# A change to a kernel

A Trainium2 kernel in Tile. Each change is traced through the code before it is run; then its result is given, and at the end why.

## The inputs

From the reference program:

~~~python
D_MODEL = 2048
BATCH = 1
SEQ = 512
DEPTH = 2
D_MIX = D_MODEL
CONV_W = D_MIX // 4
CONV_K = 3
SB_HEADS = 8
SB_HD = 128
SB_W = SB_HEADS * SB_HD
SB_BLOCK = 128
GLA_HEADS = 4
GLA_W = D_MIX - CONV_W - SB_W
GLA_DV = GLA_W // GLA_HEADS
GLA_DK = GLA_DV // 2
GLA_LR = 16
GLA_TAU = 16.0
GLA_CHUNK = 64
EPS = 1e-6
IN_SPLITS = (CONV_W,) * 4 + (SB_W,) * 4 + (GLA_HEADS * GLA_DK,) * 2 + (GLA_W,) * 2 + (GLA_LR,)
N_IN = sum(IN_SPLITS)
kernel_name = "hybrid_conv_stickbreak_gla_parallel"
_drawn_inputs = setup_inputs
def setup_inputs(seed: int = 0) -> dict:
    key = jax.random.key(seed)
    ks = jax.random.split(key, 12)
    f32 = jnp.float32
    n = lambda k, shape: jax.random.normal(k, shape, f32)
    x = n(ks[0], (BATCH, SEQ, D_MODEL))
    norm_g = 1.0 + 0.02 * n(ks[1], (DEPTH, D_MODEL))
    w_in = n(ks[2], (DEPTH, D_MODEL, N_IN)) * D_MODEL ** -0.5
    conv_w = n(ks[3], (DEPTH, CONV_K, CONV_W)) * CONV_K ** -0.5
    conv_b = 0.02 * n(ks[4], (DEPTH, CONV_W))
    sb_qn_g = 1.0 + 0.02 * n(ks[5], (DEPTH, SB_HD))
    sb_kn_g = 1.0 + 0.02 * n(ks[6], (DEPTH, SB_HD))
    gla_w_up = n(ks[7], (DEPTH, GLA_LR, GLA_HEADS * GLA_DK)) * GLA_LR ** -0.5
    gla_b_up = 0.02 * n(ks[8], (DEPTH, GLA_HEADS * GLA_DK))
    gla_on_g = 1.0 + 0.02 * n(ks[9], (DEPTH, GLA_DV))
    w_out = n(ks[10], (DEPTH, D_MIX, D_MODEL)) * (D_MIX ** -0.5) * 0.5
    return {"x": x, "norm_g": norm_g, "w_in": w_in, "conv_w": conv_w, "conv_b": conv_b,
            "sb_qn_g": sb_qn_g, "sb_kn_g": sb_kn_g, "gla_w_up": gla_w_up, "gla_b_up": gla_b_up,
            "gla_on_g": gla_on_g, "w_out": w_out}
def setup_inputs(seed=0):
    import zlib
    import numpy as np
    out = dict(_drawn_inputs(seed))
    spreads = {}
    factors = {'norm_g': 4.135,
     'conv_b': 26.472,
     'sb_qn_g': 35.278,
     'sb_kn_g': 35.661,
     'gla_b_up': 63.602,
     'gla_on_g': 64.0}
    for name, (base, spread) in spreads.items():
        noise = np.random.default_rng([zlib.crc32(name.encode()), seed]).standard_normal(out[name].shape)
        drawn = base * np.exp(spread * noise) if base else spread * noise
        out[name] = __import__('jax').numpy.asarray(drawn.astype(out[name].dtype))
    for name, factor in factors.items():
        out[name] = (out[name] * factor).astype(out[name].dtype)
    return out
~~~

## The kernel

This version passes the check below.

~~~python
import concourse.bass as bass
import concourse.tile as tile
from concourse import bass_isa, mybir
from concourse._compat import with_exitstack
F32 = mybir.dt.float32
F16 = mybir.dt.float16
BF16 = mybir.dt.bfloat16
I32 = mybir.dt.int32
U8 = mybir.dt.uint8
AF = mybir.ActivationFunctionType
ALU = mybir.AluOpType
AX = mybir.AxisListType
LNEXP = "natural_log_exp_and_others"
PSUM = bass.MemoryType.PSUM
DRAM = bass.MemoryType.DRAM
P = 128
EPS = 1e-6
TAU = 16.0
XBITS = 8.0
RED = bass_isa.ReduceOp
CV_H, CV_B, CV_C, CV_G = 0, 512, 1024, 1536
SB_Q, SB_K, SB_V, SB_G = 2048, 3072, 4096, 5120
GL_Q, GL_K, GL_V, GL_G, GL_LR = 6144, 6400, 6656, 7168, 7680
CHUNKS = ((((3, 0), (2, 512)), ((0, 0, 256), (1, 256, 256), (2, 512, 256), (3, 768, 128))),
          (((0, 0), (1, 128)), ((0, 0, 256), (1, 256, 128))))
@with_exitstack
def hybrid_trunk(ctx, tc, x, norm_g, w_in, conv_w, conv_b, sb_qn_g, sb_kn_g,
                 gla_w_up, gla_b_up, gla_on_g, w_out, out):
    nc = tc.nc
    V, S, G, T = nc.vector, nc.scalar, nc.gpsimd, nc.tensor
    depth, D = norm_g.shape
    seq = x.shape[1]
    KT = D // P
    NT = seq // P
    HK = KT // 2
    GW = 256
    LR = 16
    GX = GW + LR
    NG = D // GW
    const = ctx.enter_context(tc.tile_pool(name="const", bufs=1))
    stage = ctx.enter_context(tc.tile_pool(name="stage", bufs=3))
    wpool = ctx.enter_context(tc.tile_pool(name="wpool", bufs=3))
    big = ctx.enter_context(tc.tile_pool(name="big", bufs=4))
    work = ctx.enter_context(tc.tile_pool(name="work", bufs=2))
    small = ctx.enter_context(tc.tile_pool(name="small", bufs=2))
    psp = ctx.enter_context(tc.tile_pool(name="psp", bufs=3, space=PSUM))
    psz = ctx.enter_context(tc.tile_pool(name="psz", bufs=2, space=PSUM))
    psm = ctx.enter_context(tc.tile_pool(name="psm", bufs=1, space=PSUM))
    dram = ctx.enter_context(tc.tile_pool(name="dram", bufs=1, space=DRAM))
    uid = [0]
    def nm(s):
        uid[0] += 1
        return f"{s}_{uid[0]}"
    def sm(n, tag, bufs=None):
        return small.tile([P, n], F32, tag=tag, name=nm(tag), bufs=bufs)
    def wk(shape, tag, bufs=None, dt=F32):
        return work.tile(shape, dt, tag=tag, name=nm(tag), bufs=bufs)
    def newbig(tag, shape, dt):
        return big.tile(shape, dt, tag="big", name=nm(tag))
    def bank(pool, tag):
        return pool.tile([P, 512], F32, tag=tag, name=nm("ps" + tag))
    def bank2():
        return psz.tile([P, 2, 512], F32, tag="z", name=nm("psz"))
    S.preload_act_table_set(LNEXP)
    xin = x.rearrange("b s d -> (b s) d")
    xs = dram.tile([seq, D], F32, tag="xs", name="xs")
    xt = [newbig("x", [P, 2, D], F32) for _ in range(2)]
    def xload(t):
        nc.sync.dma_start(xt[t // 2][:, t % 2, :], xin[t * P:(t + 1) * P, :])
    grow = wk([4, D // 4], "e")
    nc.sync.dma_start(grow, norm_g[0].rearrange("(r c) -> r c", r=4))
    ngr = const.tile([P, depth, KT], F32, tag="ngr", name="ngr")
    S.dma_start(ngr, norm_g.rearrange("l (p k) -> p l k", k=KT))
    xload(0)
    ones = const.tile([P, 1], F32, tag="ones", name="ones")
    V.memset(ones, 1.0)
    epst = const.tile([P, 1], F32, tag="epst", name="epst")
    V.memset(epst, EPS)
    colno = wk([P, P], "gy", 1)
    V.tensor_tensor_scan(colno, ones.to_broadcast([P, P]), ones.to_broadcast([P, P]), -1.0, ALU.mult, ALU.add)
    parno = wk([P, 32], "raw", 1)
    V.transpose(parno, colno[:, :32])
    for q in range(1, 4):
        qs = slice(32 * q, 32 * q + 32)
        V.tensor_scalar(parno[qs], parno[qs], 32.0 * q, None, ALU.add)
    pno = parno[:, :1]
    ident = const.tile([P, P], F32, tag="ident", name="ident")
    V.tensor_scalar(ident, colno, pno, None, ALU.is_equal)
    LEV = [64, 32, 16, 8, 4, 2, 1, 0]
    masks = const.tile([P, len(LEV), P], U8, tag="masks", name="masks")
    def make_masks():
        bits = wk([P, 2, P], "e", dt=I32)
        V.tensor_copy(bits[:, 0, :], colno)
        V.tensor_copy(bits[:, 1, :], pno.to_broadcast([P, P]))
        V.tensor_tensor(bits[:, 0, :], bits[:, 0, :], bits[:, 1, :], ALU.bitwise_xor)
        far = bits[:, 1, :].bitcast(F32)
        V.tensor_copy(far, bits[:, 0, :])
        V.tensor_scalar(bits[:, 1, :], bits[:, 1, :], 0x7F800000, None, ALU.bitwise_and)
        for li, h in enumerate(LEV):
            V.tensor_scalar(masks[:, li, :], far, float(h), None, ALU.is_equal)
    avg = const.tile([P, P], F32, tag="avg", name="avg")
    G.memset(avg, 1.0 / P)
    lrT = const.tile([P, seq], F32, tag="lrT", name="lrT")
    G.memset(lrT, 0.0)
    wup = const.tile([P, depth, 256], F32, tag="wup", name="wup")
    G.memset(wup, 0.0)
    attd = const.tile([P, NT, 2, P], F32, tag="attd", name="attd")
    att16 = [const.tile([P, NT, 2, P], F16, tag=f"att{i}", name=f"att{i}") for i in range(2)]
    HT = P // 2
    src16 = [[const.tile([P, seq], F16, tag=f"src{b}{i}", name=f"src{b}{i}") for i in range(2)] for b in range(2)]
    tgt16 = [[const.tile([P, NT, 2, HT], F16, tag=f"tgt{b}{i}", name=f"tgt{b}{i}") for i in range(2)] for b in range(2)]
    G.memset(attd, 0.0)
    def gains(l):
        gb = [wk([P, D // 2], "g") for _ in range(2)]
        for h in range(2):
            S.dma_start(gb[h], norm_g[l, h * (D // 2):(h + 1) * (D // 2)].partition_broadcast(P))
        return gb
    NP = depth * (12 + 4 + 1 + 1 + 2 + 1)
    prow = wk([NP, P], "e")
    base = {}
    rows = []
    r = 0
    for nm_, ap, n in (
        ("cw", conv_w.rearrange("l j (k c) -> (l j k) c", c=P), depth * 12),
        ("cb", conv_b.rearrange("l (k c) -> (l k) c", c=P), depth * 4),
        ("qn", sb_qn_g, depth),
        ("kn", sb_kn_g, depth),
        ("bu", gla_b_up.rearrange("l (k c) -> (l k) c", c=P), depth * 2),
        ("on", gla_on_g, depth),
    ):
        rows.append((prow[r:r + n, :], ap))
        base[nm_] = r
        r += n
    rows.append((wup[:LR], gla_w_up.rearrange("l r c -> r l c")))
    par = const.tile([P, NP], F32, tag="par", name="par")
    def pcol(k, i):
        return par[:, base[k] + i:base[k] + i + 1]
    def allmax(src, n, tag):
        gm = sm(n, tag + "gm")
        G.partition_all_reduce(gm, src, P, RED.absmax)
        return gm
    def pow2(dst, m, lift, tag):
        c = sm(dst.shape[-1], tag + "pc")
        V.tensor_scalar(c, m, 2.0 ** -90, None, ALU.max)
        V.tensor_scalar(c.bitcast(I32), c.bitcast(I32), 0x7F800000, None, ALU.bitwise_and)
        V.tensor_scalar(dst, c, 2.0 ** lift, None, ALU.mult)
    def rsqrt(dst, src, scale, n, tag):
        r0 = sm(n, tag + "r0")
        S.activation(r0, src, AF.Ln, scale=scale, bias=epst)
        S.activation(r0, r0, AF.Exp, scale=-0.5)
        m = sm(n, tag + "rm")
        V.tensor_scalar(m, src, scale, EPS, ALU.mult, ALU.add)
        t = sm(n, tag + "rt")
        V.scalar_tensor_tensor(t, r0, -0.5, r0, ALU.mult, ALU.mult)
        V.tensor_tensor(t, t, m, ALU.mult)
        V.scalar_tensor_tensor(dst, t, 1.5, r0, ALU.add, ALU.mult)
    xun = const.tile([P, depth], F32, tag="xun", name="xun")
    kg = const.tile([P, depth], F32, tag="kg", name="kg")
    zun = const.tile([P, depth], F32, tag="zun", name="zun")
    nzun = const.tile([P, depth], F32, tag="nzun", name="nzun")
    nbu = const.tile([P, depth, 2], F32, tag="nbu", name="nbu")
    onmax = const.tile([P, depth], F32, tag="onmax", name="onmax")
    gmx = sm(depth, "gmx")
    V.tensor_reduce(gmx, ngr, AX.X, ALU.max, apply_absolute_value=True)
    gps = bank(psm, "m")
    T.transpose(gps[:depth, :P], gmx, ident)
    gtop = sm(depth + 1, "gtop")
    V.tensor_reduce(gtop[:depth, depth:], gps[:depth, :P], AX.X, ALU.max)
    V.tensor_scalar(gtop[:depth, :depth], ident[:depth, :depth], gtop[:depth, depth:], None, ALU.mult)
    T.matmul(gps[:, P:P + depth], ones[:depth].to_broadcast([depth, P]), gtop[:depth, :depth], start=True, stop=True)
    pow2(xun, gps[:, P:P + depth], -XBITS, "x")
    xsc = const.tile([P, depth], F32, tag="xsc", name="xsc")
    V.tensor_scalar(xsc.bitcast(I32), xun.bitcast(I32), -1.0, float(254 << 23), ALU.mult, ALU.add)
    gb = []
    sel = sm(4, "sel")[:4]
    V.tensor_scalar(sel, ident[:4, :4], xsc[:4, 0:1], None, ALU.mult)
    for h in range(2):
        ps = bank2()
        for i in range(2):
            r = 2 * h + i
            T.matmul(ps[:, i, :], sel[:, r:r + 1].to_broadcast([4, P]), grow, start=True, stop=True)
        gb.append(wk([P, D // 2], "g"))
        S.activation(gb[h], ps.rearrange("p a c -> p (a c)"), AF.Copy)
    identb = const.tile([P, P], BF16, tag="identb", name="identb")
    V.tensor_copy(identb, ident)
    negi = wk([P, P], "ga", dt=F16)
    V.tensor_scalar(negi, ident, -1.0, None, ALU.mult)
    cmask = const.tile([P, P], BF16, tag="cmask", name="cmask")
    V.tensor_scalar(cmask, colno, pno, -1e30, ALU.is_ge, ALU.mult)
    make_masks()
    for a in src16[0] + src16[1] + tgt16[0] + tgt16[1]:
        V.memset(a, 0.0)
    def layer_consts():
        pps = bank(psm, "m")
        T.transpose(pps[:, :NP], prow, ident[:NP, :NP])
        V.tensor_copy(par, pps[:, :NP])
        for l in range(depth):
            V.tensor_reduce(onmax[:, l:l + 1], pcol("on", l), AX.X, ALU.max, apply_absolute_value=True)
            V.tensor_scalar(onmax[:, l:l + 1], onmax[:, l:l + 1], float(P) ** 0.5, None, ALU.mult)
            gq = sm(2, "kg")
            V.scalar_tensor_tensor(gq[:, 0:1], pcol("qn", l), float(P) ** -0.5, pcol("kn", l), ALU.mult, ALU.mult)
            V.tensor_scalar(gq[:, 1:2], allmax(gq[:, 0:1], 1, "k"), 2.0 ** -20, None, ALU.max)
            pow2(zun[:, l:l + 1], gq[:, 1:2], -20.0, "k")
            V.tensor_scalar(nzun[:, l:l + 1], zun[:, l:l + 1], -1.0, None, ALU.mult)
            V.reciprocal(gq[:, 1:2], zun[:, l:l + 1])
            V.tensor_scalar(kg[:, l:l + 1], gq[:, 0:1], gq[:, 1:2], 2.0 ** -10, ALU.mult, ALU.mult)
            V.tensor_scalar(nbu[:, l, :], par[:, base["bu"] + 2 * l:base["bu"] + 2 * l + 2], -1.0, None, ALU.mult)
    specs = []
    for l in range(depth):
        for cols in ([(GL_V, GW)], [(GL_V + GW, GW), (GL_LR, LR)], [(GL_Q, GW)], [(GL_K, GW)],
                     [(GL_G, GW)], [(GL_G + GW, GW)]):
            specs.append((l, w_in, cols))
        conv = [[(l, w_in, [(c0 + j * GW, GW)]) for c0 in (CV_H, CV_C, CV_G, CV_B)] for j in range(2)]
        specs += conv[0]
        for j in range(4):
            for c0 in (SB_V, SB_G, SB_Q, SB_K):
                specs.append((l, w_in, [(c0 + j * GW, GW)]))
        specs += conv[1]
        for gi in range(NG):
            specs.append((l, w_out, [(gi * GW, GW)]))
    ratio = {}
    loaded = {}
    cursor = [0]
    def load(i):
        if i < 3:
            load_(i)
        else:
            with tc.high_priority():
                load_(i)
    staged, peak, scales = {}, {}, {}
    def fetch(i):
        l, src, cols = specs[i]
        staged[i] = st = []
        for h in range(2):
            s_ = stage.tile([P, HK, GX], F32, tag="st", name=nm("st"))
            o = 0
            for c0, w in cols:
                nc.sync.dma_start(
                    s_[:, :, o:o + w],
                    src[l, h * HK * P:(h + 1) * HK * P, c0:c0 + w].rearrange("(k p) n -> p k n", p=P))
                o += w
            st.append(s_)
    def wmax(i, h):
        n = sum(c[1] for c in specs[i][2])
        if h == 0:
            peak[i] = sm(2, "wm")
        V.tensor_reduce(peak[i][:, h:h + 1], staged[i][h][:, :, :n], AX.XY, ALU.max, apply_absolute_value=True)
    def wscale(i):
        l, src, cols = specs[i]
        gm = allmax(peak.pop(i), 2, "w")
        m = sm(1, "wq")
        V.tensor_tensor(m, gm[:, 0:1], gm[:, 1:2], ALU.max)
        p2 = sm(1, "wp")
        pow2(p2, m, -14.0, "w")
        sc = sm(1, "ws")
        V.reciprocal(sc, p2)
        u = sm(1, "wu", bufs=6)
        sw = None
        if src is w_out:
            sw = sm(8, "wsr")
            V.tensor_scalar(sw, ratio[l][0], sc, None, ALU.mult)
            V.tensor_tensor(u, p2, ratio[l][1], ALU.mult)
        else:
            V.tensor_tensor(u, p2, xun[:, l:l + 1], ALU.mult)
        loaded[i] = ([], u)
        scales[i] = (sc, sw)
    def wparts(i, h):
        sc, sw = scales[i]
        return [(slice(2 * j, 2 * j + 2), sw[:, h * 4 + j:h * 4 + j + 1]) for j in range(4)] \
            if sw is not None else [(slice(0, HK), sc)]
    def whi(i, h):
        n = sum(c[1] for c in specs[i][2])
        wh = wpool.tile([P, HK, GX], F16, tag="wh", name=nm("wh"))
        wl = wpool.tile([P, HK, GX], F16, tag="wl", name=nm("wl"))
        for ks, s_ in wparts(i, h):
            S.activation(wh[:, ks, :n], staged[i][h][:, ks, :n], AF.Copy, scale=s_)
        loaded[i][0].append((wh, wl))
    def wlo(i, h):
        n = sum(c[1] for c in specs[i][2])
        wh, wl = loaded[i][0][h]
        for ks, s_ in wparts(i, h):
            V.scalar_tensor_tensor(wl[:, ks, :n], staged[i][h][:, ks, :n], s_, wh[:, ks, :n],
                                   ALU.mult, ALU.subtract)
    def load_(i):
        fetch(i)
        for h in range(2):
            wmax(i, h)
        wscale(i)
        for h in range(2):
            whi(i, h)
            wlo(i, h)
    def weights():
        i = cursor[0]
        cursor[0] += 1
        for j in (i, i + 1):
            if j < len(specs) and j not in loaded:
                load(j)
        return loaded.pop(i)
    fetch(0)
    for t in range(1, NT):
        xload(t)
    fetch(1)
    for dst, ap in rows:
        nc.sync.dma_start(dst, ap)
    ssq = sm(NT * NG, "ssq").rearrange("p (t g) -> p t g", g=NG)
    xscale = {}
    def xnorm(l, t):
        tot = ssq[:, t, 0:1]
        if l:
            tot = sm(1, "xtot")
            V.tensor_reduce(tot, ssq[:, t, :], AX.X, ALU.add)
        rstd = sm(1, "xrstd")
        rsqrt(rstd, tot, 1.0 / D, 1, "x")
        if l:
            rs_ = sm(1, "xrs")
            V.tensor_tensor(rs_, rstd, xsc[:, l:l + 1], ALU.mult)
            rstd = rs_
        xscale[t] = rstd
    def xgain(t, h):
        xv = xt[t // 2][:, t % 2, h * (D // 2):(h + 1) * (D // 2)]
        V.scalar_tensor_tensor(xv, xv, xscale[t], gb[h], ALU.mult, ALU.mult)
    xps = {}
    def xhigh(t, h, dst):
        xv = xt[t // 2][:, t % 2, :]
        xps[t, h] = ps = bank2().rearrange("p a (k c) -> p (a k) c", c=P)
        for i in range(HK):
            k = h * HK + i
            T.matmul(ps[:, i, :], xv[:, k * P:(k + 1) * P], ident, start=i % 4 == 0, stop=True, is_transpose=True,
                     skip_group_check=True)
        S.activation(dst[0][:, t, h * HK:(h + 1) * HK, :], ps, AF.Copy)
    def xlow(t, h, dst, on_pe):
        ps = xps.pop((t, h))
        xh, xl = (a[:, t, h * HK:(h + 1) * HK, :] for a in dst)
        if not on_pe:
            V.tensor_tensor(xl, ps, xh, ALU.subtract)
            return
        for i in range(0, HK, 4):
            T.matmul(ps[:, i:i + 4, :], negi, xh[:, i:i + 4, :], start=False, stop=True, skip_group_check=True)
        S.activation(xl, ps, AF.Copy)
    def xprep(l, t, dst):
        xnorm(l, t)
        for h in range(2):
            xgain(t, h)
            xhigh(t, h, dst)
            xlow(t, h, dst, False)
    def halves(tag):
        return [newbig(tag, [P, NT, KT, P], F16) for _ in range(2)]
    mix = halves("x")
    def xsquare(t):
        jk = wk([P, D], "zw", dt=BF16)
        S.activation(jk, xt[t // 2][:, t % 2, :], AF.Square, accum_out=ssq[:, t, 0:1])
        xnorm(0, t)
    with tc.manual_schedule(engines={mybir.EngineType.DVE, mybir.EngineType.Activation}):
        xsquare(0)
        wmax(0, 0)
        xgain(0, 0)
        wmax(0, 1)
        xgain(0, 1)
        wscale(0)
        xhigh(0, 0, mix)
        whi(0, 0)
        xhigh(0, 1, mix)
        whi(0, 1)
        wlo(0, 0)
        xsquare(1)
        xlow(0, 0, mix, True)
        xlow(0, 1, mix, True)
        wlo(0, 1)
        xgain(1, 0)
        xgain(1, 1)
        xhigh(1, 0, mix)
        xhigh(1, 1, mix)
        xsquare(2)
        xlow(1, 0, mix, True)
        xlow(1, 1, mix, True)
        xgain(2, 0)
        xgain(2, 1)
        wmax(1, 0)
        xhigh(2, 0, mix)
        xhigh(2, 1, mix)
        xsquare(3)
        xlow(2, 0, mix, True)
        xlow(2, 1, mix, True)
        wmax(1, 1)
        xgain(3, 0)
        xgain(3, 1)
        wscale(1)
        xhigh(3, 0, mix)
        xhigh(3, 1, mix)
        whi(1, 0)
        xlow(3, 0, mix, True)
        xlow(3, 1, mix, True)
        wlo(1, 0)
        whi(1, 1)
        wlo(1, 1)
    for l in range(depth):
        last = l == depth - 1
        xh, xl = mix
        def project_cols():
            w, u = weights()
            ps = [bank(psp, "p") for _ in range(2)]
            for h in range(2):
                wh, wl = w[h]
                for c, o in enumerate(ps):
                    cs = slice(c * P, (c + 1) * P)
                    for kk in range(HK):
                        k = h * HK + kk
                        st_ = (h == 0 and kk == 0)
                        en = (h == 1 and kk == HK - 1)
                        T.matmul(o, wh[:, kk, cs], xh[:, :, k, :], start=st_, stop=False)
                        T.matmul(o, wh[:, kk, cs], xl[:, :, k, :], start=False, stop=False)
                        T.matmul(o, wl[:, kk, cs], xh[:, :, k, :], start=False, stop=en)
            return ps, u
        def tok_mm(o, ah, al, w, t, k, n, st_, en):
            wh, wl = w[k // HK]
            kk = k % HK
            T.matmul(o, ah[:, t, k, :], wh[:, kk, :n], start=st_, stop=False, skip_group_check=True)
            T.matmul(o, ah[:, t, k, :], wl[:, kk, :n], start=False, stop=False, skip_group_check=True)
            T.matmul(o, al[:, t, k, :], wh[:, kk, :n], start=False, stop=en, skip_group_check=True)
        def project_toks(ah, al, late=()):
            w, u = weights()
            ps = [bank(psp, "p") for _ in range(2)]
            rounds = [[k for k in range(h * HK, (h + 1) * HK) if k not in late] for h in range(2)] + [list(late)]
            lastk = [q for q in rounds if q][-1][-1]
            for ks in rounds:
                for t in range(NT):
                    o = ps[t // 2][:, (t % 2) * GW:(t % 2 + 1) * GW]
                    for k in ks:
                        tok_mm(o, ah, al, w, t, k, GW, k == 0 and t % 2 == 0, k == lastk)
            return ps, u
        def project_by_token(ah, al, n):
            w, u = weights()
            ps = []
            for t in range(NT):
                o = bank(psp, "p")
                for i, (a_, part) in enumerate(((ah, 0), (ah, 1), (al, 0))):
                    for k in range(KT):
                        T.matmul(o[:, :n], a_[:, t, k, :], w[k // HK][part][:, k % HK, :n],
                                 start=i == 0 and k == 0, stop=i == 2 and k == KT - 1)
                ps.append(o)
                yield t, o, u
        def gate(ps, u, mx=None):
            g = wk([P, 2, seq], "g")
            for c in range(2):
                y = wk([P, seq], "gy", 1)
                S.activation(y, ps[c], AF.Copy, scale=u)
                a = wk([P, seq], "ga")
                S.activation(a, y, AF.Abs)
                S.activation(a, a, AF.Exp, scale=-1.0)
                S.activation(a, a, AF.Ln, bias=1.0)
                V.scalar_tensor_tensor(a, y, 0.0, a, ALU.min, ALU.subtract)
                S.activation(a, a, AF.Exp)
                V.tensor_tensor(g[:, c, :], y, a, ALU.mult)
            if mx is not None:
                V.tensor_reduce(mx, g, AX.XY, ALU.max, apply_absolute_value=True)
            return g
        mix = halves("m")
        mh, ml = mix
        pmix = sm(8, "pmix")
        def mixscale(j, m, tag, top=11.0):
            pow2(pmix[:, j:j + 1], m, -top, tag)
            s_ = sm(1, tag + "smix")
            V.reciprocal(s_, pmix[:, j:j + 1])
            return s_
        def mixsplit(k, y, s_, t0=0):
            y3 = y.rearrange("p (t c) -> p t c", c=P)
            ts_ = slice(t0, t0 + y3.shape[1])
            S.activation(mh[:, ts_, k, :], y3, AF.Copy, scale=s_)
            V.scalar_tensor_tensor(ml[:, ts_, k, :], y3, s_, mh[:, ts_, k, :], ALU.mult, ALU.subtract)
        gv = [wk([P, 2, NT, GW], "v", dt=F16) for _ in range(2)]
        gu = sm(2, "gu")
        def split_v(v, t, o):
            S.activation(v[:, 0, t, :], o, AF.Copy, scale=2.0 ** -20)
            V.scalar_tensor_tensor(v[:, 1, t, :], o, 2.0 ** -20, v[:, 0, t, :], ALU.mult, ALU.subtract)
        for t, o, u in project_by_token(xh, xl, GW):
            split_v(gv[0], t, o[:, :GW])
        if l == 0:
            layer_consts()
        V.tensor_scalar(gu[:, 0:1], u, 2.0 ** 41, None, ALU.mult)
        tp = bank(psm, "m")
        for t, o, u in project_by_token(xh, xl, GX):
            split_v(gv[1], t, o[:, :GW])
            lr = sm(LR, "lr")
            V.tensor_scalar(lr, o[:, GW:GX], u, None, ALU.mult)
            T.transpose(tp[:LR, t * P:(t + 1) * P], lr, ident)
        V.tensor_scalar(gu[:, 1:2], u, 2.0 ** 41, None, ALU.mult)
        V.tensor_copy(lrT[:LR, :], tp[:LR, :])
        Pc = wk([P, 2, seq], "raw", 1)
        for p in range(2):
            gp = bank(psm, "m")
            T.matmul(gp, wup[:, l, p * P:(p + 1) * P], lrT, start=True, stop=True)
            bcol = par[:, base["bu"] + 2 * l + p:base["bu"] + 2 * l + p + 1]
            a = wk([P, seq], "ga")
            S.activation(a, gp, AF.Abs, bias=bcol)
            S.activation(a, a, AF.Exp, scale=-1.0)
            S.activation(a, a, AF.Ln, bias=1.0)
            r_ = wk([P, seq], "gy", 1)
            S.activation(r_, gp, AF.Relu, bias=nbu[:, l, p:p + 1], scale=-1.0)
            V.tensor_tensor(a, a, r_, ALU.add)
            for t in range(NT):
                ts_ = slice(t * P, (t + 1) * P)
                V.tensor_tensor_scan(Pc[:, p, ts_], ones.to_broadcast([P, P]), a[:, ts_], 0.0, ALU.mult, ALU.add)
        nT = sm(2 * NT, "nT").rearrange("p (a t) -> p a t", a=2)
        V.tensor_scalar(nT, Pc.rearrange("p a (t c) -> p a t c", c=P)[:, :, :, P - 1], -1.0 / TAU, None, ALU.mult)
        nT01 = sm(2, "nT01")
        V.tensor_tensor(nT01, nT[:, :, 0], nT[:, :, 1], ALU.add)
        qk = []
        qku = []
        for tag in ("qT", "kT"):
            ps, u = project_cols()
            mx = sm(2, tag + "mx")
            for c in range(2):
                V.tensor_reduce(mx[:, c:c + 1], ps[c], AX.X, ALU.max, apply_absolute_value=True)
            gm = allmax(mx, 2, tag)
            m = sm(1, tag + "m")
            V.tensor_tensor(m, gm[:, 0:1], gm[:, 1:2], ALU.max)
            p2 = sm(1, tag + "p2")
            pow2(p2, m, -14.0, tag)
            s_ = sm(1, tag + "s")
            V.reciprocal(s_, p2)
            o = wk([P, 2, seq], tag)
            for c in range(2):
                S.activation(o[:, c, :], ps[c], AF.Copy, scale=s_)
            qk.append(o)
            un = sm(1, tag + "un")
            V.tensor_tensor(un, p2, u, ALU.mult)
            qku.append(un)
        gq, gk = qk
        att_u = sm(1, "attu")
        V.tensor_scalar(att_u, qku[0], qku[1], 0.125, ALU.mult, ALU.mult)
        V.tensor_scalar(gu, gu, att_u, None, ALU.mult)
        gg, gsc = [], []
        for p in range(2):
            ps, u = project_cols()
            gmx = sm(1, "ggm")
            gg.append(gate(ps, u, gmx))
            m = sm(1, "gb")
            V.tensor_tensor(m, gmx, onmax[:, l:l + 1], ALU.mult)
            gsc.append(mixscale(6 + p, m, "g"))
        def split_src(e, dst, b):
            hi, lo = (dst(a) for a in src16[b])
            S.activation(hi, e, AF.Copy)
            V.tensor_tensor(lo, e, hi, ALU.subtract)
        def split_tgt(e, b):
            for hh in range(2):
                hs = slice(hh * HT, (hh + 1) * HT)
                eh = e[hs].rearrange("p (g c) -> p g c", c=HT)
                hi, lo = (a[hs, :, hh, :] for a in tgt16[b])
                S.activation(hi, eh, AF.Copy)
                V.tensor_tensor(lo, eh, hi, ALU.subtract)
        def mm3(o, sb, ss, tb, g0, g1):
            for i, (a, b) in enumerate(((0, 0), (0, 1), (1, 0))):
                T.matmul(o, src16[sb][a][:, ss], tgt16[tb][b][:, g0:g1].rearrange("p g h c -> p (g h c)"),
                         start=i == 0, stop=i == 2)
        tsl = [slice(t * P, (t + 1) * P) for t in range(NT)]
        for p in range(2):
            Pp, q_, k_ = Pc[:, p, :], gq[:, p, :], gk[:, p, :]
            for li, h in enumerate(LEV[:-1]):
                b = li % 2
                e = wk([P, 2, seq // 2], "e")
                def sides(a):
                    a4 = a.rearrange("p (b s j) -> p b s j", s=2, j=h)
                    return a4[:, :, 0, :], a4[:, :, 1, :]
                (P0, P1), (k0, _), (_, q1) = sides(Pp), sides(k_), sides(q_)
                e0, e1 = (e[:, i, :].rearrange("p (b j) -> p b j", j=h) for i in range(2))
                if h > 1:
                    ref = P0[:, :, h - 1:h].to_broadcast([P, seq // (2 * h), h])
                    V.tensor_tensor(e0, P0, ref, ALU.subtract)
                    V.tensor_tensor(e1, ref, P1, ALU.subtract)
                    S.activation(e, e, AF.Exp, scale=1.0 / TAU)
                    V.scalar_tensor_tensor(e0, e0, 1.0, k0, ALU.min, ALU.mult)
                    split_src(e0, lambda a: sides(a)[0], b)
                else:
                    V.tensor_tensor(e1, P0, P1, ALU.subtract)
                    S.activation(e[:, 1, :], e[:, 1, :], AF.Exp, scale=1.0 / TAU)
                    split_src(k_, lambda a: a, b)
                V.scalar_tensor_tensor(e1, e1, 1.0, q1, ALU.min, ALU.mult)
                split_tgt(e[:, 1, :], b)
                aps = bank2()[:, 0, :]
                for t in range(NT):
                    mm3(aps[:, tsl[t]], b, tsl[t], b, t, t + 1)
                V.copy_predicated(
                    attd.rearrange("p t h (b s j) -> p (t h) b s j", s=2, j=h)[:, :, :, 1, :],
                    masks[:, li, :].rearrange("p (o b s j) -> p o b s j", o=1, s=2, j=h)[:, :, :, 1, :].to_broadcast(
                        [P, 2 * NT, HT // h, h]),
                    aps.rearrange("p (t b j) -> p t b j", t=2 * NT, j=h))
            aps = bank2()
            for b in range(2):
                split_tgt(q_[:, b * 256:(b + 1) * 256], b)
                for t in range(2):
                    mm3(aps[:, b, t * 256:(t + 1) * 256], 0, tsl[2 * b + t], b, 2 * t, 2 * t + 2)
            for t in range(NT):
                V.copy_predicated(attd[:, t].rearrange("p h (g c) -> p g h c", g=2),
                                  masks[:, len(LEV) - 1, :].rearrange("p (g o c) -> p g o c", o=1, g=2).to_broadcast(
                                      [P, 2, 2, HT]),
                                  aps[:, t // 2, (t % 2) * 256:(t % 2 + 1) * 256].rearrange(
                                      "p (g h c) -> p g h c", g=2, h=2))
            for two, bias in ((0, (nT[:, p, 0:1], None, nT[:, p, 2:3], None)),
                              (1, (nT01[:, p:p + 1], nT[:, p, 1:2], None, nT[:, p, 2:3]))):
                e = wk([P, 2, 256], "e")
                n = [0, 0]
                for t in range(NT):
                    tgt = int(t >= 2 if two else t % 2)
                    et = e[:, tgt, n[tgt] * P:(n[tgt] + 1) * P]
                    n[tgt] += 1
                    S.activation(et, Pp[:, tsl[t]], AF.Exp, scale=(-1.0 if tgt else 1.0) / TAU,
                                 bias=bias[t] if bias[t] is not None else 0.0)
                    V.scalar_tensor_tensor(et, et, 1.0, (q_ if tgt else k_)[:, tsl[t]], ALU.min, ALU.mult)
                split_src(e[:, 0, :], lambda a: a[:, :256], two)
                split_tgt(e[:, 1, :], two)
            for i in range(NT):
                S.activation(att16[0][:, i], attd[:, i], AF.Copy, scale=2.0 ** -21)
                V.scalar_tensor_tensor(att16[1][:, i], attd[:, i], 2.0 ** -21, att16[0][:, i], ALU.mult, ALU.subtract)
            ax = [wk([P, 2, 512], tag, dt=F16) for tag in ("za", "za", "e")]
            aps = bank2()
            mm3(aps[:, 0, :256], 0, tsl[0], 0, 0, 2)
            mm3(aps[:, 0, 256:], 0, tsl[1], 0, 2, 4)
            mm3(aps[:, 1, :], 1, tsl[0], 1, 0, 4)
            aps2 = bank2()
            mm3(aps2[:, 0, :], 1, tsl[1], 1, 0, 4)
            for a, o in zip(ax, (aps[:, 0], aps[:, 1], aps2[:, 0])):
                S.activation(a[:, 0], o, AF.Copy, scale=2.0 ** -21)
                V.scalar_tensor_tensor(a[:, 1], o, 2.0 ** -21, a[:, 0], ALU.mult, ALU.subtract)
            ops2 = bank2()
            for hh in range(2):
                ops_ = ops2[:, hh, :]
                seqmm = [(tsl[t], t, [a[:, t, hh, :] for a in att16]) for t in range(NT)]
                for t, cs, a, g0, g1 in ((0, tsl[1], ax[0], 0, 2), (2, tsl[3], ax[0], 2, 4),
                                         (0, slice(256, 512), ax[1], 0, 4), (1, slice(256, 512), ax[2], 0, 4)):
                    seqmm.append((cs, t, [a[:, i].rearrange("p (g h c) -> p g h c", h=2, c=HT)[:, g0:g1, hh, :]
                                          for i in range(2)]))
                for i, (cs, t, a) in enumerate(seqmm):
                    for n, (vi, ai) in enumerate(((0, 0), (0, 1), (1, 0))):
                        T.matmul(ops_[:, cs], gv[p][:, vi, t, hh * P:(hh + 1) * P], a[ai], start=i == n == 0,
                                 stop=i == len(seqmm) - 1 and n == 2, skip_group_check=True)
            for hh in range(2):
                ops_ = ops2[:, hh, :]
                o_ = wk([P, seq], "za")
                V.tensor_scalar(o_, ops_, gu[:, p:p + 1], None, ALU.mult)
                sq = wk([P, seq], "e")
                S.activation(sq, o_, AF.Square)
                ms = bank(psm, "m")
                T.matmul(ms, avg, sq, start=True, stop=True)
                r_ = wk([P, seq], "e")
                S.activation(r_, ms, AF.Ln, bias=epst)
                S.activation(r_, r_, AF.Exp, scale=-0.5)
                V.tensor_tensor(sq, r_, r_, ALU.mult)
                V.scalar_tensor_tensor(sq, ms, EPS, sq, ALU.add, ALU.mult)
                V.tensor_scalar(sq, sq, -0.5, 1.5, ALU.mult, ALU.add)
                V.tensor_tensor(r_, r_, sq, ALU.mult)
                V.tensor_tensor(o_, o_, r_, ALU.mult)
                V.scalar_tensor_tensor(o_, o_, pcol("on", l), gg[p][:, hh, :], ALU.mult, ALU.mult)
                mixsplit(12 + 2 * p + hh, o_, gsc[p])
        def weight_ratio():
            pmx = allmax(pmix, 8, "r")
            V.tensor_reduce(pmx[:, 0:1], pmx, AX.X, ALU.max)
            pmx = pmx[:, 0:1]
            rp = sm(1, "rpm")
            V.reciprocal(rp, pmx)
            rt_ = sm(8, "ratio")
            V.tensor_scalar(rt_, pmix, rp, None, ALU.mult)
            ratio[l] = (rt_, pmx)
        def conv_in(j):
            ps, u = project_cols()
            hb = wk([P, 2, seq], "qT")
            for c in range(2):
                S.activation(hb[:, c, :], ps[c], AF.Copy, scale=u)
            ps, u = project_cols()
            uc = wk([P, 2, seq], "raw", 1) if j else wk([P, 2, seq], "zw")
            for c in range(2):
                V.scalar_tensor_tensor(uc[:, c, :], ps[c], u, hb[:, c, :], ALU.mult, ALU.mult)
            y = wk([P, 2, seq], "kT")
            for c in range(2):
                ch = 2 * j + c
                def w_(i):
                    return pcol("cw", (l * 3 + i) * 4 + ch)
                V.tensor_scalar(y[:, c, :], uc[:, c, :], w_(2), pcol("cb", l * 4 + ch), ALU.mult, ALU.add)
                for d in (1, 2):
                    V.scalar_tensor_tensor(y[:, c, d:], uc[:, c, :seq - d], w_(2 - d), y[:, c, d:], ALU.mult, ALU.add)
            return y
        def conv_out(j, y):
            ps, u = project_cols()
            g = gate(ps, u)
            V.tensor_tensor(y, y, g, ALU.mult)
            bound = sm(2, "cm")
            def limit(m):
                V.tensor_reduce(m, y, AX.XY, ALU.max, apply_absolute_value=True)
                return m
            if j:
                V.tensor_scalar(bound[:, 1:2], limit(bound[:, 0:1]), loaded[cursor[0]][1], 2.0 ** 35, ALU.mult, ALU.mult)
                s_ = mixscale(j, bound[:, 1:2], "c", 14.0)
                weight_ratio()
            ps, u = project_cols()
            for c in range(2):
                V.scalar_tensor_tensor(y[:, c, :], ps[c], u, y[:, c, :], ALU.mult, ALU.mult)
            if not j:
                s_ = mixscale(j, limit(bound[:, 0:1]), "c")
            for c in range(2):
                mixsplit(2 * j + c, y[:, c, :], s_)
        conv_out(0, conv_in(0))
        for j in range(4):
            bm = sm(2, "bm")
            ps, u = project_toks(xh, xl)
            vhl = wk([P, 2, NT, GW], "v", dt=F16)
            vh, vl = vhl[:, 0], vhl[:, 1]
            for b in range(2):
                bs = slice(2 * b, 2 * b + 2)
                v3 = ps[b].rearrange("p (a c) -> p a c", a=2)
                S.activation(vh[:, bs, :], v3, AF.Copy, scale=2.0 ** -20)
                V.scalar_tensor_tensor(vl[:, bs, :], v3, 2.0 ** -20, vh[:, bs, :], ALU.mult, ALU.subtract)
            V.tensor_reduce(bm[:, 0:1], vh, AX.XY, ALU.max, apply_absolute_value=True)
            vu = sm(2, "vu")
            V.tensor_scalar(vu[:, 0:1], u, 2.0 ** 20, None, ALU.mult)
            V.tensor_scalar(vu[:, 1:2], u, 2.0 ** 6, None, ALU.mult)
            ps, u = project_cols()
            g = gate(ps, u, bm[:, 1:2])
            gm = allmax(bm[:, 0:1], 1, "b")
            m = sm(1, "sbm")
            V.scalar_tensor_tensor(m, gm, vu[:, 0:1], bm[:, 1:2], ALU.mult, ALU.mult)
            s_ = mixscale(2 + j, m, "b")
            qkT = []
            for tag, gain in (("qT", 2.0 ** 10), ("kT", kg[:, l:l + 1])):
                ps, u = project_toks(xh, xl)
                sq = sm(8, "qs")
                for t in range(NT):
                    for hh in range(2):
                        jk = wk([P, P], "jk", 1, dt=BF16)
                        o = (t % 2) * GW + hh * P
                        S.activation(jk, ps[t // 2][:, o:o + P], AF.Square, accum_out=sq[:, 2 * t + hh:2 * t + hh + 1])
                u2 = sm(1, "qu2")
                V.tensor_scalar(u2, u, u, 1.0 / P, ALU.mult, ALU.mult)
                rs = sm(8, "qr")
                rsqrt(rs, sq, u2, 8, "q")
                V.tensor_scalar(rs, rs, u, None, ALU.mult)
                raw = wk([P, NT, GW], "raw", 1)
                for b in range(2):
                    V.tensor_tensor(raw[:, 2 * b:2 * b + 2, :].rearrange("p a (h c) -> p (a h) c", c=P),
                                    ps[b].rearrange("p (a c) -> p a c", c=P),
                                    rs[:, 4 * b:4 * b + 4].rearrange("p (a o) -> p a o", o=1).to_broadcast([P, 4, P]),
                                    ALU.mult)
                nT_ = wk([P, 2, 2, seq], tag, dt=F16)
                tp = bank2()
                for hh in range(2):
                    for t in range(NT):
                        T.transpose(tp[:, hh, t * P:(t + 1) * P], raw[:, t, hh * P:(hh + 1) * P], ident)
                S.activation(nT_[:, 0], tp, AF.Copy, scale=gain)
                V.scalar_tensor_tensor(nT_[:, 1], tp, gain, nT_[:, 0], ALU.mult, ALU.subtract)
                qkT.append(nT_)
            qT, kT = qkT
            for hh in range(2):
                for qtiles, regs in CHUNKS:
                    q0 = min(t for t, _ in qtiles)
                    zw = sum(n for _, _, n in regs)
                    z = bank2().rearrange("p a c -> p (a c)")
                    for t, o in qtiles:
                        for i, (a_, b_) in enumerate(((0, 0), (0, 1), (1, 0))):
                            T.matmul(z[:, o:o + (t + 1) * P], qT[:, a_, hh, tsl[t]], kT[:, b_, hh, :(t + 1) * P],
                                     start=i == 0 and o % 512 == 0, stop=False, skip_group_check=True)
                        T.matmul(z[:, o + t * P:o + (t + 1) * P], identb, cmask, start=False, stop=True,
                                 skip_group_check=True)
                    a = wk([P, zw], "za")
                    zs = zun[:, l:l + 1]
                    S.activation(a, z[:, :zw], AF.Abs, scale=zs)
                    S.activation(a, a, AF.Exp, scale=-1.0)
                    S.activation(a, a, AF.Ln, bias=1.0)
                    w = wk([P, zw], "zw")
                    S.activation(w, z[:, :zw], AF.Relu, scale=nzun[:, l:l + 1])
                    V.scalar_tensor_tensor(w, w, -1.0, a, ALU.mult, ALU.subtract)
                    V.scalar_tensor_tensor(a, z[:, :zw], zs, w, ALU.mult, ALU.subtract)
                    for t, o in qtiles:
                        back = a[:, o:o + (t + 1) * P][:, ::-1]
                        V.tensor_tensor_scan(back, ones.to_broadcast([P, (t + 1) * P]), back, 0.0,
                                             ALU.mult, ALU.add)
                    V.tensor_tensor(w[:, :zw - 1], w[:, :zw - 1], a[:, 1:], ALU.subtract)
                    S.activation(w, w, AF.Exp)
                    wT = bank2().rearrange("p a c -> p (a c)")
                    for kt, ko, n in regs:
                        for t, o in qtiles:
                            if t >= kt:
                                c0 = ko + n - (q0 + 2 - t) * P
                                T.transpose(wT[:, c0:c0 + P], w[:, o + kt * P:o + (kt + 1) * P], ident)
                    wh, wl = (wk([P, zw], "w" + c, 1, F16) for c in "hl")
                    S.activation(wh, wT[:, :zw], AF.Copy, scale=2.0 ** 14)
                    V.scalar_tensor_tensor(wl, wT[:, :zw], 2.0 ** 14, wh, ALU.mult, ALU.subtract)
                    op = bank(psm, "m")[:, :2 * P]
                    hs = slice(hh * P, (hh + 1) * P)
                    for i, (kt, ko, n) in enumerate(regs):
                        for a_, b_ in ((vh, wh), (vh, wl), (vl, wh)):
                            T.matmul(op[:, 2 * P - n:], a_[:, kt, hs], b_[:, ko:ko + n], start=i == 0 and b_ is wh and a_ is vh,
                                     stop=i == len(regs) - 1 and a_ is vl, skip_group_check=True)
                    y = wk([P, 2 * P], "e")
                    V.scalar_tensor_tensor(y, op, vu[:, 1:2], g[:, hh, q0 * P:(q0 + 2) * P], ALU.mult, ALU.mult)
                    mixsplit(4 + 2 * j + hh, y, s_, q0)
        conv_out(1, conv_in(1))
        if not last:
            xt = [newbig("x", [P, 2, D], F32) for _ in range(2)]
            ssq = sm(NT * NG, "ssq").rearrange("p (t g) -> p t g", g=NG)
            gb = gains(l + 1)
        res_src = xin if l == 0 else xs
        def finish(gi, t, n, ps, u, rt, ot):
            cs = slice(gi * GW, (gi + 1) * GW)
            dst = ot[:, t:t + n, :] if last else xt[t // 2][:, t % 2:t % 2 + n, cs]
            V.scalar_tensor_tensor(dst, ps.rearrange("p (a c) -> p a c", c=GW)[:, :n, :], u, rt[:, t:t + n, :],
                                   ALU.mult, ALU.add)
            to = out[0] if last else xs
            nc.sync.dma_start(to[t * P:(t + n) * P, cs].rearrange("(t p) c -> p t c", p=P), dst)
            if not last:
                for i in range(n):
                    jk = wk([P, GW], "xjk", 1, dt=BF16)
                    S.activation(jk, dst[:, i, :], AF.Square, accum_out=ssq[:, t + i, gi:gi + 1])
        for gi in range(NG):
            rt = wk([P, NT, GW], "qT")
            S.dma_start(rt, res_src[:, gi * GW:(gi + 1) * GW].rearrange("(t p) c -> p t c", p=P))
            ot = wk([P, NT, GW], "kT") if last else None
            if gi == NG - 1:
                for t, o, u in project_by_token(mh, ml, GW):
                    finish(gi, t, 1, o[:, :GW], u, rt, ot)
                    if not last:
                        with tc.high_priority():
                            xprep(l + 1, t, mix)
            else:
                ps, u = project_toks(mh, ml, (2, 3) if gi < 2 else ())
                for b in range(2):
                    finish(gi, 2 * b, 2, ps[b], u, rt, ot)
_INS = ["x", "norm_g", "w_in", "conv_w", "conv_b", "sb_qn_g", "sb_kn_g",
        "gla_w_up", "gla_b_up", "gla_on_g", "w_out"]
_OUTS = [((1, 512, 2048), "float32")]
def kernel(**inputs):
    import numpy as _np
    import concourse.bacc as _bacc
    import concourse.tile as _tile
    from concourse import mybir as _mybir
    from concourse.bass_utils import run_bass_kernel_spmd as _run
    nc = _bacc.Bacc("TRN2", target_bir_lowering=False, num_devices=1)
    arrays, args = {}, []
    for name in _INS:
        a = _np.ascontiguousarray(inputs[name])
        arrays[f"in_{name}_dram"] = a
        args.append(nc.dram_tensor(f"in_{name}_dram", a.shape, _mybir.dt.from_np(a.dtype), kind="ExternalInput").ap())
    for i, (shape, dtype) in enumerate(_OUTS):
        dt = _mybir.dt.from_np(_np.dtype(dtype))
        args.append(nc.dram_tensor(f"out_{i}_dram", shape, dt, kind="ExternalOutput").ap())
    with _tile.TileContext(nc, schedule_with_timeline_sim=True) as tc:
        hybrid_trunk(tc, *args)
    r = _run(nc, [arrays], core_ids=[0])
    got = tuple(r.results[0][f"out_{i}_dram"] for i in range(len(_OUTS)))
    return got[0]
~~~

## The check

Each version is built for the chip and then run in the instruction-level simulator with its race detector on. The run must end, and the outputs must be finite and agree with the reference within bounds. A version can fail by a data race, a semaphore race, a deadlock, NaN or inf, wrong values, a read of memory that it has not written, or a refusal by the build. The simulator fills memory that was never written with NaN and refuses most reads of bytes that still belong to an earlier tile. Tile gives a tile its slot at its first write; tiles of one tag take their slots in the order in which the code first writes them, while other ready work may be reordered; a deadlock over slots is found when the kernel is built.

## Change 1, to the kernel above

~~~diff
--- before.py
+++ after.py
@@ -72,6 +72,8 @@
     ngr = const.tile([P, depth, KT], F32, tag="ngr", name="ngr")
     S.dma_start(ngr, norm_g.rearrange("l (p k) -> p l k", k=KT))
     xload(0)
+    order = tc.manual_schedule(engines={mybir.EngineType.DVE, mybir.EngineType.Activation})
+    order.__enter__()
     ones = const.tile([P, 1], F32, tag="ones", name="ones")
     V.memset(ones, 1.0)
     epst = const.tile([P, 1], F32, tag="epst", name="epst")
@@ -174,7 +176,7 @@
     gb = []
     sel = sm(4, "sel")[:4]
     V.tensor_scalar(sel, ident[:4, :4], xsc[:4, 0:1], None, ALU.mult)
-    for h in range(2):
+    def spread(h):
         ps = bank2()
         for i in range(2):
             r = 2 * h + i
@@ -187,9 +189,6 @@
     V.tensor_scalar(negi, ident, -1.0, None, ALU.mult)
     cmask = const.tile([P, P], BF16, tag="cmask", name="cmask")
     V.tensor_scalar(cmask, colno, pno, -1e30, ALU.is_ge, ALU.mult)
-    make_masks()
-    for a in src16[0] + src16[1] + tgt16[0] + tgt16[1]:
-        V.memset(a, 0.0)
     def layer_consts():
         pps = bank(psm, "m")
         T.transpose(pps[:, :NP], prow, ident[:NP, :NP])
@@ -350,49 +349,54 @@
         jk = wk([P, D], "zw", dt=BF16)
         S.activation(jk, xt[t // 2][:, t % 2, :], AF.Square, accum_out=ssq[:, t, 0:1])
         xnorm(0, t)
-    with tc.manual_schedule(engines={mybir.EngineType.DVE, mybir.EngineType.Activation}):
-        xsquare(0)
-        wmax(0, 0)
-        xgain(0, 0)
-        wmax(0, 1)
-        xgain(0, 1)
-        wscale(0)
-        xhigh(0, 0, mix)
-        whi(0, 0)
-        xhigh(0, 1, mix)
-        whi(0, 1)
-        wlo(0, 0)
-        xsquare(1)
-        xlow(0, 0, mix, True)
-        xlow(0, 1, mix, True)
-        wlo(0, 1)
-        xgain(1, 0)
-        xgain(1, 1)
-        xhigh(1, 0, mix)
-        xhigh(1, 1, mix)
-        xsquare(2)
-        xlow(1, 0, mix, True)
-        xlow(1, 1, mix, True)
-        xgain(2, 0)
-        xgain(2, 1)
-        wmax(1, 0)
-        xhigh(2, 0, mix)
-        xhigh(2, 1, mix)
-        xsquare(3)
-        xlow(2, 0, mix, True)
-        xlow(2, 1, mix, True)
-        wmax(1, 1)
-        xgain(3, 0)
-        xgain(3, 1)
-        wscale(1)
-        xhigh(3, 0, mix)
-        xhigh(3, 1, mix)
-        whi(1, 0)
-        xlow(3, 0, mix, True)
-        xlow(3, 1, mix, True)
-        wlo(1, 0)
-        whi(1, 1)
-        wlo(1, 1)
+    xsquare(0)
+    wmax(0, 0)
+    spread(0)
+    xgain(0, 0)
+    wmax(0, 1)
+    spread(1)
+    xgain(0, 1)
+    wscale(0)
+    xhigh(0, 0, mix)
+    xsquare(1)
+    whi(0, 0)
+    xgain(1, 0)
+    xgain(1, 1)
+    xhigh(0, 1, mix)
+    whi(0, 1)
+    wlo(0, 0)
+    wlo(0, 1)
+    xlow(0, 0, mix, True)
+    xlow(0, 1, mix, True)
+    xhigh(1, 0, mix)
+    xhigh(1, 1, mix)
+    xsquare(2)
+    xlow(1, 0, mix, True)
+    xlow(1, 1, mix, True)
+    xsquare(3)
+    xgain(2, 0)
+    xgain(2, 1)
+    wmax(1, 0)
+    xhigh(2, 0, mix)
+    xhigh(2, 1, mix)
+    xgain(3, 0)
+    xgain(3, 1)
+    wmax(1, 1)
+    wscale(1)
+    xlow(2, 0, mix, True)
+    xlow(2, 1, mix, True)
+    whi(1, 0)
+    xhigh(3, 0, mix)
+    xhigh(3, 1, mix)
+    wlo(1, 0)
+    xlow(3, 0, mix, True)
+    xlow(3, 1, mix, True)
+    whi(1, 1)
+    wlo(1, 1)
+    make_masks()
+    for a in src16[0] + src16[1] + tgt16[0] + tgt16[1]:
+        V.memset(a, 0.0)
+    order.__exit__(None, None, None)
     for l in range(depth):
         last = l == depth - 1
         xh, xl = mix
@@ -433,7 +437,7 @@
             ps = []
             for t in range(NT):
                 o = bank(psp, "p")
-                for i, (a_, part) in enumerate(((ah, 0), (ah, 1), (al, 0))):
+                for i, (a_, part) in enumerate(((ah, 0), (al, 0), (ah, 1))):
                     for k in range(KT):
                         T.matmul(o[:, :n], a_[:, t, k, :], w[k // HK][part][:, k % HK, :n],
                                  start=i == 0 and k == 0, stop=i == 2 and k == KT - 1)
~~~

### Trace

1. The diff, hunk by hunk.
 - `order = tc.manual_schedule(...)` with `order.__enter__()` starts the DVE/ACT fixed order before `ones`, instead of just before `xsquare(0)`.
 - `for h in range(2):` becomes `def spread(h):`. It touches PSUM tag "z" (2 slots), tag "g" (2 slots), `sel` and `grow`.
 - `make_masks()` and the `src16`/`tgt16` memsets leave this place.
 - The schedule body is reordered, with `spread(0)` and `spread(1)` inside it. Masks and memsets go to its end, then `order.__exit__`. Tags touched include "z", "xrstd", "st", "wh", "wl", "wm", "ws" and "e".
 - `project_by_token` sums in the order (ah,0), (al,0), (ah,1).

2. Names in `spread`. `ps`, `i` and `r` become locals, and nothing later reads the old ones. `gb` is only mutated by `gb.append`, so the closure sees the outer list. `xgain` reads `gb[h]`: `spread(0)` stands before `xgain(0, 0)` and `spread(1)` before `xgain(0, 1)`, so `gb[0]` and `gb[1]` exist and are written. The later `gb = gains(l + 1)` runs after all these calls. `identb` sits at outer indentation and stays outside the function.

3. PSUM tag "z", two slots of two banks. First writes come in this order: spread(0) slot 0, spread(1) slot 1, xhigh(0,0) slot 0, xhigh(0,1) slot 1, xhigh(1,0) slot 0, xhigh(1,1) slot 1, then (2,0), (2,1), (3,0), (3,1). Can an ordered ACT instruction wait for a release that stands behind it?
 - xhigh(0,0) needs spread(0)'s `S.activation(gb[h], ...)`, which is earlier on ACT.
 - xhigh(0,1) needs the copy of spread(1), also earlier.
 - xhigh(1,0) needs `xlow(0, 0, mix, True)`, and xhigh(1,1) needs xlow(0,1). Both stand before them.
 - xhigh(2,0) and (2,1) come after xlow(1,0) and xlow(1,1).
 - xhigh(3,0) and (3,1) come after xlow(2,0) and xlow(2,1).
 Every release precedes its waiter.

4. Accumulation bits. Each xhigh starts each of its two banks with `start=i % 4 == 0`, so bits left by spread's matmuls are cleared. The fp32 transposes then set the bits, as the Trainium skill's PSUM page states, and xlow's `negi` matmul with `start=False` adds. xhigh(0,1) between xhigh(0,0) and xlow(0,0) writes the other slot, so it clears nothing of the first.

5. Data order in `xt`. `xgain` scales in place, so `xsquare(t)` must come first and `xhigh(t,h)` after. t=0: xsquare, gain 0, gain 1, high 0, high 1. t=1: xsquare(1) before xgain(1,0), then xhigh(1,0). t=2 and t=3: xsquare(2) and xsquare(3) both come before xgain(2,0), and xgain(3,*) before xhigh(3,0). All hold.

6. Tag "xrstd", two slots, held in `xscale[t]`. xsquare(2) takes tile 0's slot, whose last readers xgain(0,0) and xgain(0,1) are earlier. xsquare(3) takes tile 1's slot, and xgain(1,0) and (1,1) stand before xsquare(2). Tiles 2 and 3 are then live together in two slots, which fits. The "zw" junk tiles are dead after their own activation.

7. Stage tag "st", three slots. fetch(0) takes two and fetch(1) half 0 the third; fetch(1) half 1 waits for staged[0][0], read last by `whi(0, 0)` and `wlo(0, 0)`. In code order, the sync DMAs have xload(1..3) before fetch(1), with the `rows` DMAs behind it. Before `wlo(0, 0)`, the ordered engines need DMA data only from grow, ngr, x tiles 0 and 1 and fetch(0), none of it behind the blocked DMA. `wmax(1, 1)` comes well after `wlo(0, 0)`. No cycle. `wm`, `ws` and `wgm` have two slots for two loads.

8. Tags "wh" and "wl", three slots each. whi(0,0), whi(0,1) and whi(1,0) fill them; `whi(1, 1)` must wait until spec 0's token products have read wh(0,0), and `wlo(1, 1)` likewise. Those products use "p" with three slots for four tokens, so token 3 needs `split_v` of token 0 on ACT and DVE, written after the block. Does the new tail add a dependency there? In the kernel above the block also ends with `whi(1, 1)` and `wlo(1, 1)`, under the same wait, and that version passes, so split_v may issue ahead of them. After the change, only masks and memsets follow wlo(1,1) in the chain. Token products of spec 0 read `xh`, `xl`, `wh` and `wl`; split_v writes `gv`. None needs `masks`, `src16` or `tgt16`. The xlow(3,*) copies that token 3 needs precede `whi(1, 1)` on ACT. The cycle does not form.

9. The late `make_masks`. It reads `colno` ("gy", one slot) and `pno` ("raw", one slot). The next writers of those tags are `r_` and `Pc` in the gate section, after project_by_token on spec 1, which needs wlo(1,1) anyway; they are written later in code, so they wait for make_masks. Its `bits` has tag "e": the first-write order is now grow, prow, bits. prow takes the free second slot; bits takes grow's, released by spread(1)'s matmuls. The following "e" tile, in the GLA levels, waits for prow or bits; `layer_consts` releases prow by its transpose. `layer_consts` needs bank "m", free after `pow2(xun, ...)`, and is outside the chain. No loop.

10. Readers of moved data. `masks` is first read by `copy_predicated` in the GLA, and src16/tgt16 by mm3; both come after the loop starts. At the levels with h > 1 the writers `split_src` and `split_tgt` touch only parts, and the zeroes beneath them are written earlier in code, so Tile orders the writes. `cmask`, `negi` and `identb` remain in their old place.

11. The early part under fixed order. `ones`, `colno`, `parno`, `ident`, the reduce of `ngr`, `gps`, `pow2`, `xsc` and `sel` are a chain in which each input is produced earlier or by DMA, PE or Pool work not waiting on later DVE code. The context manager is entered and left once by hand, with no pool opened between.

12. The sum order. `start=i == 0 and k == 0` and `stop=i == 2 and k == KT - 1` still mark first and last. The three products are the same pairs, so only fp32 rounding changes. `al` is ready by its tracked writes.

13. Forecast: no fault is found. The riskiest change is the longer fixed DVE chain behind `wlo(1, 1)`; it closes because spec 0's products and `split_v` read nothing written by `make_masks` or the memsets. A pass is expected, with a residual risk of a slot deadlock in the build.

Verdict before the run: it passes the check (chance of passing: 88 in 100).

### Result

The version passed the check.

## Why change 1 passed

A near version deadlocked:

~~~text
DeadlockException: Deadlock detected!
Tile wh_72_388 (needed by I-390, InstActivation from kernel.py::275) is waiting for a slot of tag 'wh' of pool 'wpool' (bufs=3); all of that tag's slots are held by wh_42_242, wh_45_257, wh_68_364.
Tile st_123_943 (needed by I-944, InstDMACopy from kernel.py::237) is waiting for a slot of tag 'st' of pool 'stage' (bufs=3); all of that tag's slots are held by st_16_167, st_93_666, st_94_668.
Tile psp_110_802 (needed by I-803, InstMatmult from kernel.py::442) is waiting for a slot of tag 'p' of pool 'psp' (bufs=3); all of that tag's slots are held by psp_106_694, psp_108_748, psp_84_580.
[cut]
~~~

From that version to this one:

~~~diff
--- before.py
+++ after.py
@@ -390,7 +390,7 @@
     xhigh(3, 1, mix)
     wlo(1, 0)
-    whi(1, 1)
     xlow(3, 0, mix, True)
     xlow(3, 1, mix, True)
+    whi(1, 1)
     wlo(1, 1)
     make_masks()
~~~

The place most easily broken is the ACT order around `whi(1, 1)`. Tags "wh" and "wl" have three slots each; those of "wh" are taken by `whi(0, 0)`, `whi(0, 1)` and `whi(1, 0)`. The fourth "wh" tile needs wh(0,0) released, so all four token products of spec 0 must first read it. Token 3's `al` product reads `xl` of token 3, which `xlow(3, 0, mix, True)` and `xlow(3, 1, mix, True)` write on ACT. Here both stand before `whi(1, 1)`, so the release can happen.

The near version puts `whi(1, 1)` ahead of both copies, and the manual schedule keeps ACT in that order. The message fits: wh_72_388 waits while wh_42_242, wh_45_257 and wh_68_364 hold all three slots. Counting `nm` calls in the code, psp_84_580 is likely token 3 of spec 0, which lacks its `xl`, and psp_106_694 and psp_108_748 are tokens 0 and 1 of spec 1, held up for want of `whi(1, 1)`. The "st" and "p" waits are likely consequences.

The deciding rule is in the code: a slot wait inside a fixed engine order must not depend on an instruction placed later in that order. The kernel before the change also had both `xlow(3, ...)` ahead of `whi(1, 1)`.

On a chip. No chip run of this version is shown, and a pass in the simulator leaves that open.

The trace in hindsight. The forecast was right. Step 8 decided it: it named the three "wh" slots, the wait of `whi(1, 1)` on spec 0's token products, and "The xlow(3,*) copies that token 3 needs precede `whi(1, 1)` on ACT." The near version differs in just that order and deadlocks. Step 13 put its emphasis on the masks and memsets behind `wlo(1, 1)`, while the near version broke at the `xlow` order. The pass bears out step 8's inference that `split_v` may issue ahead of the block's tail, and settles step 13's residual doubt about a slot deadlock and, in the simulator only, the changed summing order of step 12.

To carry over. When instructions are reordered inside a fixed engine order, take each one whose tile must wait for a slot, list what releases that slot, and check that every producer those readers need on the same engine stands earlier in the order.
